# A change to a kernel

A Trainium2 kernel in raw Bass. Each change is traced through the code before it is run; then its result is given, and at the end why.

## The inputs

From the reference program:

~~~python
D_MODEL = 1024
BATCH = 1
SEQ = 1024
DEPTH = 1
RET_HEADS = 8
RET_QK = 64
RET_V = 64
RET_WIDTH = RET_HEADS * RET_V
DIFF_HEADS = 4
DIFF_QK = 64
DIFF_V = 2 * DIFF_QK
DIFF_WIDTH = DIFF_HEADS * DIFF_V
MIX_WIDTH = RET_WIDTH + DIFF_WIDTH
W_RQ = RET_HEADS * RET_QK
W_RK = RET_HEADS * RET_QK
W_RV = RET_WIDTH
W_RG = RET_WIDTH
W_DQ = DIFF_HEADS * 2 * DIFF_QK
W_DK = DIFF_HEADS * 2 * DIFF_QK
W_DV = DIFF_WIDTH
IN_WIDTH = W_RQ + W_RK + W_RV + W_RG + W_DQ + W_DK + W_DV
IN_SPLITS = (W_RQ, W_RQ + W_RK, W_RQ + W_RK + W_RV, W_RQ + W_RK + W_RV + W_RG,
             W_RQ + W_RK + W_RV + W_RG + W_DQ, W_RQ + W_RK + W_RV + W_RG + W_DQ + W_DK)
CHUNK = 128
Q_BLOCK = 128
ROPE_BASE = 10000.0
SUBLN_EPS = 1e-5
LN_EPS = 1e-5
N_EXPERTS = 16
N_GROUPS = 4
EXPERTS_PER_GROUP = N_EXPERTS // N_GROUPS
TOP_K = 2
D_EXPERT = 512
ALPHA = (2 * DEPTH) ** 0.25
BETA = (8 * DEPTH) ** -0.25
N_MOD = 6
kernel_name = 'hybrid_retention_diffattn_moe_deepnorm_adaln'
~~~

The reference program's inputs, by name, type and shape:

~~~text
x: float32 [1, 1024, 1024]
c: float32 [1, 1024]
w_ada: float32 [1, 1024, 6144]
b_ada: float32 [1, 6144]
w_in: float32 [1, 1024, 3584]
w_out: float32 [1, 1024, 1024]
lambda_q1: float32 [1, 64]
lambda_k1: float32 [1, 64]
lambda_q2: float32 [1, 64]
lambda_k2: float32 [1, 64]
diff_subln: float32 [1, 128]
ln_mix_g: float32 [1, 1024]
ln_mix_b: float32 [1, 1024]
ln_ffn_g: float32 [1, 1024]
ln_ffn_b: float32 [1, 1024]
router_w: float32 [1024, 16]
router_b: float32 [16]
w_gate: float32 [1, 16, 1024, 512]
w_up: float32 [1, 16, 1024, 512]
w_down: float32 [1, 16, 512, 1024]
~~~

## The kernel

This version passes the check below. Parts that the changes do not touch are left out, as marked.

~~~python
import math
from contextlib import ExitStack
import concourse.bass as bass
from concourse import mybir
P = 128
D = 1024
S = 1024
NT = S // P
KC = D // P
H = 512
RET_H, DH = 8, 64
PAIRS = RET_H // 2
DIFF_H = 4
NE, NG, EPG = 16, 4, 4
DE = 512
FK = DE // P
MAX_TILES = (2 * S + NE * (P - 1)) // P
IDX_TILES = MAX_TILES + 1
assert IDX_TILES == 1 << 5 and P == 1 << 7
ALPHA = 2.0 ** 0.25
YBUF = 4
EPS = 1e-5
NEG = -1e30
BIG = 8192.0
LAMBDA_INIT = 0.8 - 0.6 * math.exp(0.0)
CONST_PARTS = [("ident", P), ("causal", P), ("neg_mask", P), ("before", P), ("cos", NT * 32), ("sin", NT * 32),
               ("v_decay", RET_H), ("q_decay", RET_H), ("chunk_decay", PAIRS), ("lower", EPG * EPG), ("steps", NT - 1)]
CONST_AT = {}
# ... lines 29 to 32 left out
CONST_W = _at
RING = 3
RQ, RK, RV, RG, DQ, DK, DV = range(7)
BLOCKS = [("ada", 0), ("ada", 1), ("ada", 2), ("ada", 3), ("in", RQ), ("in", RK), ("ada", 6), ("in", RV), ("ada", 7),
          ("in", RG), ("ada", 8), ("in", DV), ("ada", 9), ("in", DQ), ("ada", 4), ("in", DK), ("ada", 5), ("ada", 10),
          ("ada", 11), ("out", 0), ("out", 1)]
ADA_ORDER = [b for k, b in BLOCKS if k == "ada"]
PROJ_ORDER = [b for k, b in BLOCKS if k == "in"]
def slot_use(kind, b):
    n = BLOCKS.index((kind, b))
    return n % RING, n // RING + 1
def build(nc, x, c, w_ada, b_ada, w_in, w_out, lq1, lk1, lq2, lk2, subln, mix_g, mix_b, ffn_g, ffn_b, router_w,
          router_b, w_gate, w_up, w_down, consts, token_ids, out):
    f32, i32 = mybir.dt.float32, mybir.dt.int32
    ALU, ACT, AX = mybir.AluOpType, mybir.ActivationFunctionType, mybir.AxisListType
    z_rows = nc.dram_tensor("z_rows", (S, D), f32)
    slot_ids = nc.dram_tensor("slot_ids", (IDX_TILES * P, 1), i32)
    y_rows = nc.dram_tensor("y_rows", (MAX_TILES * P, D), f32)
    w_ada_v = w_ada[0].rearrange("(p k) n -> p k n", k=KC)
    w_in_v = w_in[0].rearrange("(k p) n -> p k n", p=P)
    w_out_v = w_out[0].rearrange("(k p) n -> p k n", p=P)
    x_v = x[0].rearrange("(t p) d -> p t d", p=P)
    out_v = out[0].rearrange("(t p) d -> p t d", p=P)
    with ExitStack() as ctx:
        def sb(name, shape, dt=f32):
            return ctx.enter_context(nc.sbuf_tensor(name, shape, dt))
        def sem(name):
            return ctx.enter_context(nc.semaphore(name))
        ring = [sb(f"ring{i}", [P, KC, H]) for i in range(RING)]
        A = sb("region_a", [P, 8192])
        B = sb("region_b", [P, 8192])
        C = sb("region_c", [P, 8192])
        M = sb("region_m", [P, 8192])
        V = sb("region_v", [P, 4096])
        cst = sb("cst", [P, CONST_W])
        ones = sb("ones", [P, P])
        g2b = sb("g2b", [P, D])
        b12 = sb("b12", [12, H])
        modcol = sb("modcol", [P, 4, KC])
        rw = sb("rw", [P, KC, NE])
        small = sb("small", [P, 224])
        ts_i = sb("ts_i", [1, NE + 1], i32)
        def const(name):
            a, b = CONST_AT[name]
            return cst[:, a:b]
        ident = const("ident")
# ... lines 79 to 83 left out
        x1 = A[:].rearrange("p (t d) -> p t d", t=NT)
# ... lines 85 to 94 left out
        z = C[:, 5120:7168].rearrange("p (b d) -> p b d", b=2)
        mixT = [a.rearrange("p (k n) -> p k n", k=KC) for a in (C[:, 7168:8192], V[:, 3072:4096])]
        xg = C[:, 0:1024]
        hgT = C[:, 1024:2048].rearrange("p (k n) -> p k n", k=KC)
        sg = C[:, 2048:2560]
        he = C[:, 2560:3072]
        heT = C[:, 3072:3584].rearrange("p (k n) -> p k n", k=FK)
        yb = C[:, 3584:4608]
        idx_all = C[:, 4608:4608 + IDX_TILES].bitcast(i32)
        idx_cur = C[:, 4672:4673].bitcast(i32)
        tok_i = C[:, 4680:4680 + NT].bitcast(i32)
        rt = C[:, 4736:8192]
        ygath = B[:].rearrange("p (b j d) -> p b j d", b=YBUF, j=2)
        fin = M[:, 4096:8192].rearrange("p (b d) -> p b d", b=YBUF)
        ret_out = M[:, 0:4096].rearrange("p (t n) -> p t n", t=NT)
        dif_out = M[:, 4096:8192].rearrange("p (t n) -> p t n", t=NT)
        t1 = M[:, 4096:4608]
# ... lines 112 to 120 left out
        def cols(a, n):
            return small[:, a:a + n]
# ... lines 123 to 127 left out
        stat = cols(22, 24).rearrange("p (b n) -> p b n", b=2)
        aggr = cols(46, 4).rearrange("p (b n) -> p b n", b=2)
        l_rstd, l_std, l_nb = cols(50, 2), cols(52, 2), cols(146, 2)
# ... lines 131 to 145 left out
        psum = ctx.enter_context(nc.psum_tensor("psum", [P, 8, H], f32))
        def bank(i):
            return psum[:, i, :]
        def bank2(i):
            return psum[:, i:i + 2, :].rearrange("p b n -> p (b n)")
# ... lines 151 to 181 left out
        x1_ready, zvar, zstd, zrstd = (
            sem("x1_ready"), sem("zvar"), sem("zstd"), sem("zrstd"))
        z_ready, zT_done, h2_act, h2_dve = (
            sem("z_ready"), sem("zT_done"), sem("h2_act"), sem("h2_dve"))
        logits_done, lmax_ready, lexp_done, mask_ready = (
            sem("logits_done"), sem("lmax_ready"), sem("lexp_done"), sem("mask_ready"))
# ... lines 188 to 191 left out
        starts_ready, gathered, xgT_done, hg_stored = (
            sem("starts_ready"), sem("gathered"), sem("xgT_done"), sem("hg_stored"))
        gate_done, up_done, silu_done, he_ready = (
            sem("gate_done"), sem("up_done"), sem("silu_done"), sem("he_ready"))
        heT_done, heT_stored, y_done, y_stored = (
            sem("heT_done"), sem("heT_stored"), sem("y_done"), sem("y_stored"))
        y_out, yg_free, fvar, fstd = (
            sem("y_out"), sem("yg_free"), sem("fvar"), sem("fstd"))
# ... lines 200 to 205 left out
        passed = sem("passed")
# ... lines 207 to 209 left out
        s_done = [sem(f"s_done{i}") for i in range(2)]
        exp_done = [sem(f"exp_done{i}") for i in range(2)]
        xr_in = [sem(f"xr_in{i}") for i in range(2)]
        z_out = [sem(f"z_out{i}") for i in range(2)]
        w_ready = [[sem(f"w_ready{q}{j}") for j in range(3)] for q in range(2)]
        y_in = [[sem(f"y_in{b}{j}") for j in range(2)] for b in range(YBUF)]
        out_done = [sem(f"out_done{i}") for i in range(YBUF)]
        xn_inv = sem("xn_inv")
        x1_scaled, y1_scaled, gained, biased = sem("x1_scaled"), sem("y1_scaled"), sem("gained"), sem("biased")
        block = ctx.enter_context(nc.Block())
        exp_w = [[ring[0][:], B[:, 0:4096].rearrange("p (k n) -> p k n", k=KC),
                  B[:, 4096:8192].rearrange("p (k n) -> p k n", k=FK)],
                 [ring[1][:], ring[2][:], M[:, 0:4096].rearrange("p (k n) -> p k n", k=FK)]]
        def bc(ap, shape, at):
            for d in at:
                ap = ap.unsqueeze(d)
            return ap.broadcast_to(shape)
        def wait_nonzero(engine, semaphore, count):
            if count > 0:
                engine.wait_ge(semaphore, count)
        def keys(qb):
            return (qb + 1) * P
        def mod_bank(b):
            return bank(2 if b in (0, 1, 2, 3, 6, 7, 8, 9, 4) else 7)
        def used_up(kind, b):
            if kind == "ada":
                return mod_done, ADA_ORDER.index(b) + 1
            if kind == "in":
                return proj_done, NT * (PROJ_ORDER.index(b) + 1)
            return o_done, NT
        @block.sync
        def _(sp):
            for n, (kind, b) in enumerate(BLOCKS):
                s, _ = slot_use(kind, b)
                if n >= RING:
                    sp.wait_ge(*used_up(*BLOCKS[n - RING]))
                src = {"ada": w_ada_v, "in": w_in_v, "out": w_out_v}[kind][:, :, b * H:(b + 1) * H]
                sp.dma_start(ring[s][:], src).then_inc(slot_loaded[s], 16)
            def load_expert(e, q):
                gate = w_gate[0][bass.ds(e, 1)].rearrange("o (k p) n -> p (o k) n", p=P)
                up = w_up[0][bass.ds(e, 1)].rearrange("o (k p) n -> p (o k) n", p=P)
                down = w_down[0][bass.ds(e, 1)].rearrange("o (k p) n -> p (o k) n", p=P)
                for j, src in enumerate((gate, up, down)):
                    sp.dma_start(exp_w[q][j], src).then_inc(w_ready[q][j], 16)
            sp.wait_ge(mod_done, len(ADA_ORDER))
            sp.wait_ge(s_done[1], NT * DIFF_H)
            load_expert(0, 0)
            sp.wait_ge(o_done, NT)
            load_expert(1, 1)
            sp.wait_ge(starts_ready, 1)
            with sp.Fori(1, NE // 2) as i:
                for q in range(2):
                    end = sp.value_load(ts_i[0:1, bass.ds(i * 2 + (q - 1), 1)], min_val=1, max_val=MAX_TILES)
                    sp.wait_ge(y_done, end + 1)
                    load_expert(i * 2 + q, q)
            for t in range(NT):
                sp.wait_ge(biased, t + 1)
                sp.dma_start(out_v[:, t], fin[:, t % YBUF]).then_inc(out_done[t % YBUF], 16)
            for b in range(YBUF):
                sp.wait_ge(out_done[b], 16 * NT // YBUF)
        @block.gpsimd
        def _(pool):
# ... lines 272 to 308 left out
            pool.wait_ge(ids_out, 16 * 2 * NT)
            pool.dma_start(idx_all, slot_ids.ap().rearrange("(p g) o -> p (g o)", p=P)).then_inc(ids_in, 16)
            pool.wait_ge(ids_in, 16)
            pool.wait_ge(starts_ready, 1)
            total = pool.value_load(ts_i[0:1, NE:NE + 1], min_val=NE, max_val=MAX_TILES)
            with pool.Fori(0, total + 1) as g:
                pool.wait_ge(xgT_done, g + 1)
                pool.tensor_copy(idx_cur, idx_all[:, bass.ds(g, 1)]).then_inc(idx_ready, 1)
                pool.wait_ge(idx_ready, g + 1)
                pool.sem_inc(passed, 1)
                pool.indirect_dma_start(xg, None, z_rows.ap(),
                                        bass.IndirectOffsetOnAxis(ap=idx_cur, axis=0)).then_inc(gathered, 16)
                pool.wait_ge(gathered, g * 16 + 16)
            pool.dma_start(ln_g, ffn_g[0].partition_broadcast(P)).then_inc(ffn_in, 16)
            pool.dma_start(ln_b, ffn_b[0].partition_broadcast(P)).then_inc(ffn_in, 16)
            pool.wait_ge(y_out, total * 16 + 16)
            pool.sem_inc(passed, 1)
            def gain(t):
                pool.wait_ge(fn_ready, t + 1)
                pool.tensor_tensor(fin[:, t % YBUF], fin[:, t % YBUF], ln_g, ALU.mult).then_inc(gained, 1)
            for t in range(NT):
                if t >= YBUF:
                    pool.wait_ge(yg_free, t - YBUF + 1)
                for j in range(2):
                    pool.indirect_dma_start(ygath[:, t % YBUF, j], None, y_rows.ap(),
# ... lines 334 to 342 left out
        def _(act):
# ... lines 344 to 369 left out
            def from_projection(g, dst, func=ACT.Copy, scale=1.0):
                act.wait_ge(proj_done, g + 1)
                nc.scalar.activation(dst, bank(g % 2), func, scale=scale).then_inc(proj_free[g % 2], 1)
# ... lines 373 to 410 left out
            def store_mixT(t):
                act.wait_ge(mixT_done, t + 1)
                if t >= 2:
                    act.wait_ge(o_done, t - 1)
                nc.scalar.activation(mixT[t % 2], bank2(0).rearrange("p (k n) -> p k n", k=KC), ACT.Copy
                                     ).then_inc(mixT_stored, 1)
# ... lines 417 to 429 left out
            def renormed(t):
                b = t % 2
                act.wait_ge(zvar, t + 1)
                nc.scalar.activation(z_std[:, b:b + 1], z_aggr[:, b, 1:2], ACT.Sqrt, bias=eps_c).then_inc(zstd, 1)
                act.wait_ge(zrstd, t + 1)
                if t >= 2:
                    act.wait_ge(z_out[b], 16 * (t // 2))
                    act.wait_ge(zT_done, t - 1)
                nc.scalar.activation(z[:, b], x1[:, t], ACT.Identity, scale=z_rstd[:, b:b + 1], bias=z_nb[:, b:b + 1]
                                     ).then_inc(z_ready, 1)
                act.wait_ge(z_ready, t + 1)
                nc.scalar.activation(x1[:, t], x1[:, t], ACT.Copy, scale=ALPHA).then_inc(x1_scaled, 1)
                act.dma_start(z_rows.ap()[t * P:(t + 1) * P, :], z[:, b]).then_inc(z_out[b], 16)
            def modulated(t):
                act.wait_ge(zT_done, t + 1)
                wait_nonzero(act, logits_done, t)
                for k in range(4):
                    last = nc.scalar.activation(h2T[:, k], bank(4)[:, k * P:(k + 1) * P], ACT.Identity,
                                                scale=modcol[:, 3, k:k + 1], bias=modcol[:, 2, k:k + 1])
                last.then_inc(h2_act, 1)
            store_mixT(0)
            for t in range(NT + 2):
                if t + 1 < NT:
                    store_mixT(t + 1)
                if t >= 2:
                    modulated(t - 2)
# ... lines 456 to 458 left out
                    renormed(t - 1)
            act.wait_ge(lmax_ready, 1)
            nc.scalar.activation(r_exp, r_exp, ACT.Exp).then_inc(lexp_done, 1)
            act.wait_ge(starts_ready, 1)
            total = act.value_load(ts_i[0:1, NE:NE + 1], min_val=NE, max_val=MAX_TILES)
            def modulate_gathered():
                for k in range(KC):
                    last = nc.scalar.activation(hgT[:, k], bank2(2)[:, k * P:(k + 1) * P], ACT.Identity,
                                                scale=modcol[:, 3, k:k + 1], bias=modcol[:, 2, k:k + 1])
                last.then_inc(hg_stored, 1)
            act.sem_inc(silu_done, 1)
            act.sem_inc(y_out, 16)
            act.wait_ge(xgT_done, 2)
            modulate_gathered()
            with act.Fori(0, total) as g:
                act.wait_ge(gate_done, g + 1)
                act.wait_ge(he_ready, g + 1)
                nc.scalar.activation(sg, bank(0), ACT.Silu).then_inc(silu_done, 1)
                act.wait_ge(xgT_done, g + 3)
                modulate_gathered()
                act.wait_ge(y_stored, g + 2)
                act.dma_start(y_rows.ap()[bass.ds(g * P, P), :], yb).then_inc(y_out, 16)
            def weigh(t):
                y1 = ygath[:, t % YBUF, 1]
                act.wait_ge(y_in[t % YBUF][1], 16 * (t // YBUF + 1))
                nc.scalar.activation(y1, y1, ACT.Copy, scale=gates[:, 1, t:t + 1]).then_inc(y1_scaled, 1)
            weigh(0)
            for t in range(NT):
                b = t % 2
                if t + 1 < NT:
                    weigh(t + 1)
                act.wait_ge(fvar, t + 1)
                nc.scalar.activation(l_std[:, b:b + 1], aggr[:, b, 1:2], ACT.Sqrt, bias=eps_c).then_inc(fstd, 1)
                act.wait_ge(frstd, t + 1)
                if t >= YBUF:
                    act.wait_ge(out_done[t % YBUF], 16 * (t // YBUF))
                nc.scalar.activation(fin[:, t % YBUF], x1[:, t], ACT.Identity, scale=l_rstd[:, b:b + 1],
                                     bias=l_nb[:, b:b + 1]).then_inc(fn_ready, 1)
        @block.vector
        def _(dve):
            steps = [0]
            def link(ins):
                steps[0] += 1
                ins.then_inc(dve_step, 1)
                dve.wait_ge(dve_step, steps[0])
            def mark(ins):
                steps[0] += 1
                ins.then_inc(dve_step, 1)
            def wait_marks():
                dve.wait_ge(dve_step, steps[0])
            def statistics(src, st, ag, ready):
                mark(nc.vector.bn_stats(st[:, 0:6], src[:, 0:H]))
                mark(nc.vector.bn_stats(st[:, 6:12], src[:, H:D]))
                wait_marks()
                nc.vector.bn_aggr(ag, st.rearrange("p (s n) -> p s n", s=2)).then_inc(ready, 1)
            def invert(sd, ag, rs, nb, ready):
                link(nc.vector.reciprocal(rs, sd))
                nc.vector.tensor_scalar(nb, ag[:, 0:1], rs, -1.0, ALU.mult, ALU.mult).then_inc(ready, 1)
# ... lines 517 to 696 left out
            def mix(t):
                o = dif_out[:, t].rearrange("p (h e) -> p h e", h=DIFF_H)
                link(nc.vector.tensor_tensor(o, o, bc(ssq[:, t * DIFF_H:(t + 1) * DIFF_H], [P, DIFF_H, P], (2,)), ALU.mult))
                nc.vector.tensor_tensor(o, o, bc(subg[:], [P, DIFF_H, P], (1,)), ALU.mult).then_inc(mix_ready, 1)
# ... lines 701 to 711 left out
            def renormed(t):
                b = t % 2
                dve.wait_ge(x1_ready, t + 1)
                statistics(x1[:, t], z_stat[:, b], z_aggr[:, b], zvar)
                dve.wait_ge(zstd, t + 1)
                invert(z_std[:, b:b + 1], z_aggr[:, b], z_rstd[:, b:b + 1], z_nb[:, b:b + 1], zrstd)
            def modulated(t):
                dve.wait_ge(zT_done, t + 1)
                wait_nonzero(dve, logits_done, t)
                for k in range(4, KC):
                    last = nc.vector.tensor_scalar(h2T[:, k], bank(5)[:, (k - 4) * P:(k - 3) * P],
                                                   modcol[:, 3, k:k + 1], modcol[:, 2, k:k + 1], ALU.mult, ALU.add)
                last.then_inc(h2_dve, 1)
            mix(0)
            mix(1)
            for t in range(NT + 2):
                if t + 2 < NT:
                    mix(t + 2)
                if t >= 2:
                    modulated(t - 2)
                if t < NT:
                    mixed(t)
                if 1 <= t <= NT:
                    renormed(t - 1)
            dve.wait_ge(logits_done, NT)
            dve.wait_ge(z_out[0], 16 * NT // 2)
            dve.wait_ge(z_out[1], 16 * NT // 2)
# ... lines 739 to 799 left out
            link(nc.vector.tensor_single_scalar(id_at[:], slot_i[:], 7, ALU.logical_shift_right))
            link(nc.vector.tensor_scalar(id_low, slot_i[:], P - 1, 5, ALU.bitwise_and, ALU.logical_shift_left))
            nc.vector.tensor_tensor(id_at[:], id_at[:], id_low, ALU.bitwise_or).then_inc(slots_ready, 1)
            dve.wait_ge(starts_ready, 1)
            total = dve.value_load(ts_i[0:1, NE:NE + 1], min_val=NE, max_val=MAX_TILES)
            for buffer_free in (he_ready, heT_stored, y_stored):
                dve.sem_inc(buffer_free, 1)
            with dve.Fori(0, total) as g:
                dve.wait_ge(silu_done, g + 2)
                dve.wait_ge(up_done, g + 1)
                dve.wait_ge(heT_done, g + 1)
                nc.vector.tensor_tensor(he, sg, bank(1), ALU.mult).then_inc(he_ready, 1)
                dve.wait_ge(heT_done, g + 2)
                dve.wait_ge(y_done, g + 1)
                nc.vector.tensor_copy(heT, bank(4).rearrange("p (k n) -> p k n", k=FK)).then_inc(heT_stored, 1)
                dve.wait_ge(y_done, g + 2)
                dve.wait_ge(y_out, g * 16 + 16)
                nc.vector.tensor_tensor(yb, bank2(5), g2b[:], ALU.mult).then_inc(y_stored, 1)
            def last_norm(t):
                b = t % 2
                dve.wait_ge(fstd, t + 1)
                invert(l_std[:, b:b + 1], aggr[:, b], l_rstd[:, b:b + 1], l_nb[:, b:b + 1], frstd)
            def bias(t):
                dve.wait_ge(gained, t + 1)
                nc.vector.tensor_tensor(fin[:, t % YBUF], fin[:, t % YBUF], ln_b, ALU.add).then_inc(biased, 1)
            dve.wait_ge(x1_scaled, NT)
            for t in range(NT):
                b, yb_t = t % 2, t % YBUF
                dve.wait_ge(y_in[yb_t][0], 16 * (t // YBUF + 1))
                dve.wait_ge(y1_scaled, t + 1)
                link(nc.vector.scalar_tensor_tensor(out=ygath[:, yb_t, 1], in0=ygath[:, yb_t, 0],
                                                    scalar=gates[:, 0, t:t + 1], in1=ygath[:, yb_t, 1],
                                                    op0=ALU.mult, op1=ALU.add))
                nc.vector.tensor_tensor(x1[:, t], x1[:, t], ygath[:, yb_t, 1], ALU.add).then_inc(yg_free, 1)
                dve.wait_ge(yg_free, t + 1)
                statistics(x1[:, t], stat[:, b], aggr[:, b], fvar)
                last_norm(t)
                if t >= 2:
                    bias(t - 2)
# ... lines 839 to 841 left out
        def _(pe):
# ... lines 843 to 1041 left out
            pe.wait_ge(mask_ready, 1)
            mm(bank(0)[:, 0:NT * NE], const("before"), r_mask, start=True, stop=True)
            mm(bank(1)[:, 0:NT * NE], ones[:], r_mask, start=True, stop=True).then_inc(count_done, 1)
            def turn_gathered(done):
                pe.wait_ge(gathered, done * 16 + 16)
                pe.wait_ge(hg_stored, done)
                for k in range(KC):
                    last = tr(bank2(2)[:, k * P:(k + 1) * P], xg[:, k * P:(k + 1) * P], ident)
                last.then_inc(xgT_done, 1)
            pe.wait_ge(slots_ready, 1)
            pe.wait_ge(o_free, NT)
            pe.wait_ge(av_free, NT)
            for buffer_free in (xgT_done, heT_done, y_done):
                pe.sem_inc(buffer_free, 1)
            turn_gathered(0)
            with pe.Fori(0, NE // 2) as i:
                for q in range(2):
                    first = pe.value_load(ts_i[0:1, bass.ds(i * 2 + q, 1)], min_val=0, max_val=MAX_TILES)
                    end = pe.value_load(ts_i[0:1, bass.ds(i * 2 + (q + 1), 1)], min_val=1, max_val=MAX_TILES)
                    for j in range(3):
                        pe.wait_ge(w_ready[q][j], i * 16 + 16)
                    pe.sem_inc(passed, 1)
                    w_g, w_u, w_d = exp_w[q]
                    with pe.Fori(first, end) as g:
                        pe.wait_ge(hg_stored, g + 1)
                        pe.wait_ge(silu_done, g + 1)
                        for k in range(KC):
                            last = mm(bank(0), hgT[:, k], w_g[:, k, :], start=(k == 0), stop=(k == KC - 1))
                        last.then_inc(gate_done, 1)
                        pe.wait_ge(he_ready, g + 1)
                        for k in range(KC):
                            last = mm(bank(1), hgT[:, k], w_u[:, k, :], start=(k == 0), stop=(k == KC - 1))
                        last.then_inc(up_done, 1)
                        turn_gathered(g + 1)
                        pe.wait_ge(he_ready, g + 2)
                        pe.wait_ge(heT_stored, g + 1)
                        for k in range(FK):
                            last = tr(bank(4)[:, k * P:(k + 1) * P], he[:, k * P:(k + 1) * P], ident)
                        last.then_inc(heT_done, 1)
                        pe.wait_ge(heT_stored, g + 2)
                        pe.wait_ge(y_stored, g + 1)
                        for half in range(2):
                            for k in range(FK):
                                last = mm(bank(5 + half), heT[:, k], w_d[:, k, half * H:(half + 1) * H],
                                          start=(k == 0), stop=(k == FK - 1))
                        last.then_inc(y_done, 1)
def table_of_constants():
    import numpy as np
    p = np.arange(P)
    inv = (np.float32(1.0) / np.float32(10000.0) ** (np.arange(0, DH, 2, dtype=np.float32) / np.float32(DH))).astype(np.float32)
    angle = (np.arange(S, dtype=np.float32)[:, None] * inv[None, :]).astype(np.float32).astype(np.float64)
    gamma = 1.0 - 2.0 ** (-5.0 - np.arange(RET_H))
    by_tile = lambda a: a.reshape(NT, P, 32).transpose(1, 0, 2).reshape(P, NT * 32)
    pair_head = 2 * np.arange(PAIRS)[None, :] + (p // DH)[:, None]
    parts = {
        "ident": np.eye(P),
        "causal": p[:, None] <= p[None, :],
        "neg_mask": np.where(p[None, :] <= p[:, None], 0.0, NEG),
        "before": p[:, None] < p[None, :],
        "cos": by_tile(np.cos(angle)),
        "sin": by_tile(np.sin(angle)),
        "v_decay": gamma[None, :] ** -(p[:, None] + 1.0),
        "q_decay": gamma[None, :] ** (p[:, None] + 1.0) * DH ** -0.5,
        "chunk_decay": gamma[pair_head] ** float(P),
        "lower": np.tile((np.arange(EPG)[None, :] < np.arange(EPG)[:, None]).reshape(1, -1), (P, 1)),
        "steps": np.tile(P * np.arange(1, NT)[None, :], (P, 1)),
    }
    return np.ascontiguousarray(np.concatenate([np.asarray(parts[n], np.float32) for n, _ in CONST_PARTS], axis=1))
_INS = ["x", "c", "w_ada", "b_ada", "w_in", "w_out", "lambda_q1", "lambda_k1", "lambda_q2", "lambda_k2", "diff_subln",
        "ln_mix_g", "ln_mix_b", "ln_ffn_g", "ln_ffn_b", "router_w", "router_b", "w_gate", "w_up", "w_down"]
def kernel(**inputs):
# ... lines 1113 to 1119 left out
    for name in _INS + ["consts", "token_ids"]:
        a = np.ascontiguousarray(inputs[name] if name in inputs else tables[name])
        arrays[f"in_{name}"] = a
        args.append(nc.dram_tensor(f"in_{name}", a.shape, mybir.dt.from_np(a.dtype), kind="ExternalInput").ap())
    out = nc.dram_tensor("out", (1, S, D), mybir.dt.float32, kind="ExternalOutput").ap()
# ... lines 1125 to 1128 left out
~~~

## The check

Each version is built for the chip and then run in the instruction-level simulator with its race detector on. The run must end, and the outputs must be finite and agree with the reference within bounds. A version can fail by a data race, a semaphore race, a deadlock, NaN or inf, wrong values, a read of memory that it has not written, or a refusal by the build. The simulator fills memory that was never written with NaN and refuses most reads of bytes that still belong to an earlier tile.

## Change 1, to the kernel above

~~~diff
--- before.py
+++ after.py
@@ -22,6 +22,7 @@
 EPS = 1e-5
 NEG = -1e30
 BIG = 8192.0
+QUARTERS = 4
 LAMBDA_INIT = 0.8 - 0.6 * math.exp(0.0)
 CONST_PARTS = [("ident", P), ("causal", P), ("neg_mask", P), ("before", P), ("cos", NT * 32), ("sin", NT * 32),
                ("v_decay", RET_H), ("q_decay", RET_H), ("chunk_decay", PAIRS), ("lower", EPG * EPG), ("steps", NT - 1)]
@@ -43,10 +44,11 @@
     return n % RING, n // RING + 1
 def build(nc, x, c, w_ada, b_ada, w_in, w_out, lq1, lk1, lq2, lk2, subln, mix_g, mix_b, ffn_g, ffn_b, router_w,
           router_b, w_gate, w_up, w_down, consts, token_ids, out):
-    f32, i32 = mybir.dt.float32, mybir.dt.int32
+    f32, f32r, i32 = mybir.dt.float32, mybir.dt.float32r, mybir.dt.int32
     ALU, ACT, AX = mybir.AluOpType, mybir.ActivationFunctionType, mybir.AxisListType
     z_rows = nc.dram_tensor("z_rows", (S, D), f32)
     slot_ids = nc.dram_tensor("slot_ids", (IDX_TILES * P, 1), i32)
+    x1_rows = nc.dram_tensor("x1_rows", (S, D), f32)
     y_rows = nc.dram_tensor("y_rows", (MAX_TILES * P, D), f32)
     w_ada_v = w_ada[0].rearrange("(p k) n -> p k n", k=KC)
     w_in_v = w_in[0].rearrange("(k p) n -> p k n", p=P)
@@ -58,12 +60,26 @@
             return ctx.enter_context(nc.sbuf_tensor(name, shape, dt))
         def sem(name):
             return ctx.enter_context(nc.semaphore(name))
-        ring = [sb(f"ring{i}", [P, KC, H]) for i in range(RING)]
-        A = sb("region_a", [P, 8192])
-        B = sb("region_b", [P, 8192])
-        C = sb("region_c", [P, 8192])
-        M = sb("region_m", [P, 8192])
-        V = sb("region_v", [P, 4096])
+        start_of = {}
+        def region(name, shape):
+            t = sb(name, shape)
+            start_of[name] = nc.sbuf_base - 4 * math.prod(shape[1:])
+            return t
+        ring = [region(f"ring{i}", [P, KC, H]) for i in range(RING)]
+        A = region("region_a", [P, 8192])
+        B = region("region_b", [P, 8192])
+        C = region("region_c", [P, 8192])
+        M = region("region_m", [P, 8192])
+        V = region("region_v", [P, 4096])
+        def f32r_in(name, where, at, n):
+            return nc.alloc_sbuf_tensor_at(name, [P, n], f32r, offset=start_of[where] + 4 * at)
+        gate_w = [[f32r_in(f"gate{q}_{n}", w, at, 4096) for n, at in (("hi", a0), ("lo", a1))]
+                  for q, (w, a0, a1) in enumerate((("region_b", 0, 4096), ("ring1", 0, 4096)))]
+        up_w = [f32r_in(f"up_{n}", "region_m", at, 4096) for n, at in (("hi", 0), ("lo", 4096))]
+        down_w = [f32r_in(f"down_{n}", "region_a", at, 4096) for n, at in (("hi", 0), ("lo", 4096))]
+        hg_parts = [f32r_in(f"hg_{n}", "region_c", at, D) for n, at in (("hi", 2048), ("lo", 3072))]
+        heT_parts = [f32r_in(f"heT_{n}", "region_c", at, DE) for n, at in (("hi", 5120), ("lo", 5632))]
+        raw = [ring[0][:].rearrange("p k n -> p (k n)"), V[:]]
         cst = sb("cst", [P, CONST_W])
         ones = sb("ones", [P, P])
         g2b = sb("g2b", [P, D])
@@ -95,17 +111,17 @@
         z = C[:, 5120:7168].rearrange("p (b d) -> p b d", b=2)
         mixT = [a.rearrange("p (k n) -> p k n", k=KC) for a in (C[:, 7168:8192], V[:, 3072:4096])]
         xg = C[:, 0:1024]
-        hgT = C[:, 1024:2048].rearrange("p (k n) -> p k n", k=KC)
-        sg = C[:, 2048:2560]
-        he = C[:, 2560:3072]
-        heT = C[:, 3072:3584].rearrange("p (k n) -> p k n", k=FK)
-        yb = C[:, 3584:4608]
-        idx_all = C[:, 4608:4608 + IDX_TILES].bitcast(i32)
-        idx_cur = C[:, 4672:4673].bitcast(i32)
-        tok_i = C[:, 4680:4680 + NT].bitcast(i32)
-        rt = C[:, 4736:8192]
-        ygath = B[:].rearrange("p (b j d) -> p b j d", b=YBUF, j=2)
-        fin = M[:, 4096:8192].rearrange("p (b d) -> p b d", b=YBUF)
+        hgf = C[:, 1024:2048].rearrange("p (k n) -> p k n", k=KC)
+        sg = C[:, 4096:4608]
+        he = C[:, 4608:5120]
+        yb = C[:, 6144:7168]
+        idx_all = C[:, 7168:7168 + IDX_TILES].bitcast(i32)
+        idx_cur = C[:, 7232:7233].bitcast(i32)
+        tok_i = C[:, 7240:7240 + NT].bitcast(i32)
+        rt = C[:, 4736:7168]
+        x1_end = B[:].rearrange("p (t d) -> p t d", t=NT)
+        ygath = M[:].rearrange("p (b j d) -> p b j d", b=YBUF, j=2)
+        fin = A[:, 0:4096].rearrange("p (b d) -> p b d", b=YBUF)
         ret_out = M[:, 0:4096].rearrange("p (t n) -> p t n", t=NT)
         dif_out = M[:, 4096:8192].rearrange("p (t n) -> p t n", t=NT)
         t1 = M[:, 4096:4608]
@@ -211,15 +227,24 @@
         exp_done = [sem(f"exp_done{i}") for i in range(2)]
         xr_in = [sem(f"xr_in{i}") for i in range(2)]
         z_out = [sem(f"z_out{i}") for i in range(2)]
-        w_ready = [[sem(f"w_ready{q}{j}") for j in range(3)] for q in range(2)]
+        raw_in = [sem(f"raw_in{i}") for i in range(2)]
+        hi_ready, lo_ready = sem("hi_ready"), sem("lo_ready")
+        hg_full, hg_hi_ready, heT_hi_ready = sem("hg_full"), sem("hg_hi_ready"), sem("heT_hi_ready")
+        x1_out, x1_in = sem("x1_out"), sem("x1_in")
         y_in = [[sem(f"y_in{b}{j}") for j in range(2)] for b in range(YBUF)]
         out_done = [sem(f"out_done{i}") for i in range(YBUF)]
         xn_inv = sem("xn_inv")
         x1_scaled, y1_scaled, gained, biased = sem("x1_scaled"), sem("y1_scaled"), sem("gained"), sem("biased")
         block = ctx.enter_context(nc.Block())
-        exp_w = [[ring[0][:], B[:, 0:4096].rearrange("p (k n) -> p k n", k=KC),
-                  B[:, 4096:8192].rearrange("p (k n) -> p k n", k=FK)],
-                 [ring[1][:], ring[2][:], M[:, 0:4096].rearrange("p (k n) -> p k n", k=FK)]]
+        def quarter(k):
+            return slice(k * 1024, (k + 1) * 1024)
+        def block_no(i, q, j):
+            return i * 6 + (3 * q + j)
+        def split_count(i, q, j, quarters):
+            return block_no(i, q, j) * QUARTERS + quarters
+        def raw_count(i, q, j):
+            n = 3 * q + j
+            return n % 2, i * 48 + 16 * (n // 2 + 1)
         def bc(ap, shape, at):
             for d in at:
                 ap = ap.unsqueeze(d)
@@ -245,23 +270,31 @@
                     sp.wait_ge(*used_up(*BLOCKS[n - RING]))
                 src = {"ada": w_ada_v, "in": w_in_v, "out": w_out_v}[kind][:, :, b * H:(b + 1) * H]
                 sp.dma_start(ring[s][:], src).then_inc(slot_loaded[s], 16)
-            def load_expert(e, q):
-                gate = w_gate[0][bass.ds(e, 1)].rearrange("o (k p) n -> p (o k) n", p=P)
-                up = w_up[0][bass.ds(e, 1)].rearrange("o (k p) n -> p (o k) n", p=P)
-                down = w_down[0][bass.ds(e, 1)].rearrange("o (k p) n -> p (o k) n", p=P)
-                for j, src in enumerate((gate, up, down)):
-                    sp.dma_start(exp_w[q][j], src).then_inc(w_ready[q][j], 16)
+            def load_raw(e, j, parity):
+                src = (w_gate, w_up, w_down)[j][0][bass.ds(e, 1)].rearrange("o (k p) n -> p (o k) n", p=P)
+                dst = raw[parity].rearrange("p (k n) -> p k n", k=FK if j == 2 else KC)
+                sp.dma_start(dst, src).then_inc(raw_in[parity], 16)
             sp.wait_ge(mod_done, len(ADA_ORDER))
-            sp.wait_ge(s_done[1], NT * DIFF_H)
-            load_expert(0, 0)
+            load_raw(0, 0, 0)
+            sp.wait_ge(x1_ready, NT)
             sp.wait_ge(o_done, NT)
-            load_expert(1, 1)
+            sp.wait_ge(logits_done, NT)
+            load_raw(0, 1, 1)
+            sp.wait_ge(lo_ready, QUARTERS)
+            load_raw(0, 2, 0)
+            with sp.Fori(0, NE // 2 - 1) as i:
+                for q in (1, 2):
+                    for j in range(3):
+                        sp.wait_ge(lo_ready, split_count(i, q, j - 2, QUARTERS))
+                        load_raw(i * 2 + q, j, (3 * q + j) % 2)
+            for j in range(3):
+                sp.wait_ge(lo_ready, split_count(NE // 2 - 1, 1, j - 2, QUARTERS))
+                load_raw(NE - 1, j, (3 * (NE - 1) + j) % 2)
             sp.wait_ge(starts_ready, 1)
-            with sp.Fori(1, NE // 2) as i:
-                for q in range(2):
-                    end = sp.value_load(ts_i[0:1, bass.ds(i * 2 + (q - 1), 1)], min_val=1, max_val=MAX_TILES)
-                    sp.wait_ge(y_done, end + 1)
-                    load_expert(i * 2 + q, q)
+            last_start = sp.value_load(ts_i[0:1, NE - 1:NE], min_val=1, max_val=MAX_TILES)
+            sp.wait_ge(x1_out, 16 * NT)
+            sp.wait_ge(y_done, last_start + 1)
+            sp.dma_start(x1_end, x1_rows.ap().rearrange("(t p) d -> p t d", p=P)).then_inc(x1_in, 16)
             for t in range(NT):
                 sp.wait_ge(biased, t + 1)
                 sp.dma_start(out_v[:, t], fin[:, t % YBUF]).then_inc(out_done[t % YBUF], 16)
@@ -319,6 +352,7 @@
                 pool.indirect_dma_start(xg, None, z_rows.ap(),
                                         bass.IndirectOffsetOnAxis(ap=idx_cur, axis=0)).then_inc(gathered, 16)
                 pool.wait_ge(gathered, g * 16 + 16)
+            pool.wait_ge(lo_ready, 3 * NE * QUARTERS)
             pool.dma_start(ln_g, ffn_g[0].partition_broadcast(P)).then_inc(ffn_in, 16)
             pool.dma_start(ln_b, ffn_b[0].partition_broadcast(P)).then_inc(ffn_in, 16)
             pool.wait_ge(y_out, total * 16 + 16)
@@ -440,6 +474,8 @@
                 act.wait_ge(z_ready, t + 1)
                 nc.scalar.activation(x1[:, t], x1[:, t], ACT.Copy, scale=ALPHA).then_inc(x1_scaled, 1)
                 act.dma_start(z_rows.ap()[t * P:(t + 1) * P, :], z[:, b]).then_inc(z_out[b], 16)
+                act.wait_ge(x1_scaled, t + 1)
+                act.dma_start(x1_rows.ap()[t * P:(t + 1) * P, :], x1[:, t]).then_inc(x1_out, 16)
             def modulated(t):
                 act.wait_ge(zT_done, t + 1)
                 wait_nonzero(act, logits_done, t)
@@ -447,8 +483,15 @@
                     last = nc.scalar.activation(h2T[:, k], bank(4)[:, k * P:(k + 1) * P], ACT.Identity,
                                                 scale=modcol[:, 3, k:k + 1], bias=modcol[:, 2, k:k + 1])
                 last.then_inc(h2_act, 1)
+            def split_hi(dst, parity, quarters):
+                for k in quarters:
+                    nc.scalar.activation(dst[:, quarter(k)], raw[parity][:, quarter(k)], ACT.Copy).then_inc(hi_ready, 1)
             store_mixT(0)
             for t in range(NT + 2):
+                if t == 2:
+                    act.wait_ge(raw_in[0], 16)
+                if 2 <= t < 2 + QUARTERS:
+                    split_hi(gate_w[0][0], 0, [t - 2])
                 if t + 1 < NT:
                     store_mixT(t + 1)
                 if t >= 2:
@@ -459,25 +502,56 @@
                     renormed(t - 1)
             act.wait_ge(lmax_ready, 1)
             nc.scalar.activation(r_exp, r_exp, ACT.Exp).then_inc(lexp_done, 1)
-            act.wait_ge(starts_ready, 1)
-            total = act.value_load(ts_i[0:1, NE:NE + 1], min_val=NE, max_val=MAX_TILES)
             def modulate_gathered():
                 for k in range(KC):
-                    last = nc.scalar.activation(hgT[:, k], bank2(2)[:, k * P:(k + 1) * P], ACT.Identity,
-                                                scale=modcol[:, 3, k:k + 1], bias=modcol[:, 2, k:k + 1])
-                last.then_inc(hg_stored, 1)
-            act.sem_inc(silu_done, 1)
-            act.sem_inc(y_out, 16)
-            act.wait_ge(xgT_done, 2)
-            modulate_gathered()
-            with act.Fori(0, total) as g:
+                    last = nc.scalar.activation(hg_parts[0][:, k * P:(k + 1) * P], bank2(2)[:, k * P:(k + 1) * P],
+                                                ACT.Identity, scale=modcol[:, 3, k:k + 1], bias=modcol[:, 2, k:k + 1])
+                last.then_inc(hg_hi_ready, 1)
+            def expert_tile(g, first=None, i=None, q=None):
+                if first is not None:
+                    parity, loaded = raw_count(i, q, 1)
+                    act.wait_ge(raw_in[parity], loaded)
+                    act.wait_ge(up_done, first + 1)
+                    split_hi(up_w[0], parity, range(QUARTERS))
                 act.wait_ge(gate_done, g + 1)
                 act.wait_ge(he_ready, g + 1)
                 nc.scalar.activation(sg, bank(0), ACT.Silu).then_inc(silu_done, 1)
+                if first is not None:
+                    parity, loaded = raw_count(i, q, 2)
+                    act.wait_ge(raw_in[parity], loaded)
+                    act.wait_ge(y_done, first + 1)
+                    split_hi(down_w[0], parity, range(QUARTERS))
+                act.wait_ge(heT_done, g + 2)
+                act.wait_ge(y_done, g + 1)
+                nc.scalar.activation(heT_parts[0][:], bank(4), ACT.Copy).then_inc(heT_hi_ready, 1)
                 act.wait_ge(xgT_done, g + 3)
                 modulate_gathered()
+                if first is not None:
+                    def split_next_gate():
+                        parity, loaded = raw_count(i, q, 3)
+                        act.wait_ge(raw_in[parity], loaded)
+                        split_hi(gate_w[1 - q][0], parity, range(QUARTERS))
+                    if q == 0:
+                        split_next_gate()
+                    else:
+                        with act.If(i < NE // 2 - 1):
+                            split_next_gate()
                 act.wait_ge(y_stored, g + 2)
                 act.dma_start(y_rows.ap()[bass.ds(g * P, P), :], yb).then_inc(y_out, 16)
+            act.wait_ge(starts_ready, 1)
+            act.sem_inc(silu_done, 1)
+            act.sem_inc(y_out, 16)
+            act.wait_ge(x1_out, 16 * NT)
+            act.wait_ge(xgT_done, 2)
+            modulate_gathered()
+            with act.Fori(0, NE // 2) as i:
+                for q in range(2):
+                    first = act.value_load(ts_i[0:1, bass.ds(i * 2 + q, 1)], min_val=0, max_val=MAX_TILES - 1)
+                    end = act.value_load(ts_i[0:1, bass.ds(i * 2 + (q + 1), 1)], min_val=1, max_val=MAX_TILES)
+                    expert_tile(first, first, i, q)
+                    with act.If(first + 1 < end):
+                        with act.Fori(first + 1, end) as g:
+                            expert_tile(g)
             def weigh(t):
                 y1 = ygath[:, t % YBUF, 1]
                 act.wait_ge(y_in[t % YBUF][1], 16 * (t // YBUF + 1))
@@ -492,7 +566,7 @@
                 act.wait_ge(frstd, t + 1)
                 if t >= YBUF:
                     act.wait_ge(out_done[t % YBUF], 16 * (t // YBUF))
-                nc.scalar.activation(fin[:, t % YBUF], x1[:, t], ACT.Identity, scale=l_rstd[:, b:b + 1],
+                nc.scalar.activation(fin[:, t % YBUF], x1_end[:, t], ACT.Identity, scale=l_rstd[:, b:b + 1],
                                      bias=l_nb[:, b:b + 1]).then_inc(fn_ready, 1)
         @block.vector
         def _(dve):
@@ -722,9 +796,16 @@
                     last = nc.vector.tensor_scalar(h2T[:, k], bank(5)[:, (k - 4) * P:(k - 3) * P],
                                                    modcol[:, 3, k:k + 1], modcol[:, 2, k:k + 1], ALU.mult, ALU.add)
                 last.then_inc(h2_dve, 1)
+            def split_lo(parts, parity, count):
+                for k in range(QUARTERS) if callable(count) else [count]:
+                    dve.wait_ge(hi_ready, count(k) if callable(count) else k + 1)
+                    nc.vector.tensor_tensor(parts[1][:, quarter(k)], raw[parity][:, quarter(k)],
+                                            parts[0][:, quarter(k)].bitcast(f32), ALU.subtract).then_inc(lo_ready, 1)
             mix(0)
             mix(1)
             for t in range(NT + 2):
+                if 2 <= t < 2 + QUARTERS:
+                    split_lo(gate_w[0], 0, t - 2)
                 if t + 2 < NT:
                     mix(t + 2)
                 if t >= 2:
@@ -800,21 +881,54 @@
             link(nc.vector.tensor_single_scalar(id_at[:], slot_i[:], 7, ALU.logical_shift_right))
             link(nc.vector.tensor_scalar(id_low, slot_i[:], P - 1, 5, ALU.bitwise_and, ALU.logical_shift_left))
             nc.vector.tensor_tensor(id_at[:], id_at[:], id_low, ALU.bitwise_or).then_inc(slots_ready, 1)
-            dve.wait_ge(starts_ready, 1)
-            total = dve.value_load(ts_i[0:1, NE:NE + 1], min_val=NE, max_val=MAX_TILES)
-            for buffer_free in (he_ready, heT_stored, y_stored):
-                dve.sem_inc(buffer_free, 1)
-            with dve.Fori(0, total) as g:
+            def modulate_gathered(g):
+                for k in range(KC):
+                    last = nc.vector.tensor_scalar(hgf[:, k], bank2(2)[:, k * P:(k + 1) * P],
+                                                   modcol[:, 3, k:k + 1], modcol[:, 2, k:k + 1], ALU.mult, ALU.add)
+                last.then_inc(hg_full, 1)
+                dve.wait_ge(hg_full, g + 1)
+                dve.wait_ge(hg_hi_ready, g + 1)
+                nc.vector.tensor_tensor(hg_parts[1][:].rearrange("p (k n) -> p k n", k=KC), hgf,
+                                        hg_parts[0][:].bitcast(f32).rearrange("p (k n) -> p k n", k=KC), ALU.subtract
+                                        ).then_inc(hg_stored, 1)
+            def expert_tile(g, first=None, i=None, q=None):
+                if first is not None:
+                    for j, parts in ((1, up_w), (2, down_w)):
+                        split_lo(parts, raw_count(i, q, j)[0], lambda k: split_count(i, q, j, k + 1))
                 dve.wait_ge(silu_done, g + 2)
-                dve.wait_ge(up_done, g + 1)
+                dve.wait_ge(up_done, g + 2)
                 dve.wait_ge(heT_done, g + 1)
                 nc.vector.tensor_tensor(he, sg, bank(1), ALU.mult).then_inc(he_ready, 1)
-                dve.wait_ge(heT_done, g + 2)
-                dve.wait_ge(y_done, g + 1)
-                nc.vector.tensor_copy(heT, bank(4).rearrange("p (k n) -> p k n", k=FK)).then_inc(heT_stored, 1)
+                dve.wait_ge(heT_hi_ready, g + 1)
+                nc.vector.tensor_tensor(heT_parts[1][:], bank(4), heT_parts[0][:].bitcast(f32), ALU.subtract
+                                        ).then_inc(heT_stored, 1)
+                dve.wait_ge(xgT_done, g + 3)
+                dve.wait_ge(hg_stored, g + 1)
+                modulate_gathered(g + 1)
+                if first is not None:
+                    def split_next_gate():
+                        split_lo(gate_w[1 - q], raw_count(i, q, 3)[0], lambda k: split_count(i, q, 3, k + 1))
+                    if q == 0:
+                        split_next_gate()
+                    else:
+                        with dve.If(i < NE // 2 - 1):
+                            split_next_gate()
                 dve.wait_ge(y_done, g + 2)
                 dve.wait_ge(y_out, g * 16 + 16)
                 nc.vector.tensor_tensor(yb, bank2(5), g2b[:], ALU.mult).then_inc(y_stored, 1)
+            dve.wait_ge(starts_ready, 1)
+            for buffer_free in (he_ready, heT_stored, y_stored):
+                dve.sem_inc(buffer_free, 1)
+            dve.wait_ge(xgT_done, 2)
+            modulate_gathered(0)
+            with dve.Fori(0, NE // 2) as i:
+                for q in range(2):
+                    first = dve.value_load(ts_i[0:1, bass.ds(i * 2 + q, 1)], min_val=0, max_val=MAX_TILES - 1)
+                    end = dve.value_load(ts_i[0:1, bass.ds(i * 2 + (q + 1), 1)], min_val=1, max_val=MAX_TILES)
+                    expert_tile(first, first, i, q)
+                    with dve.If(first + 1 < end):
+                        with dve.Fori(first + 1, end) as g:
+                            expert_tile(g)
             def last_norm(t):
                 b = t % 2
                 dve.wait_ge(fstd, t + 1)
@@ -822,7 +936,7 @@
             def bias(t):
                 dve.wait_ge(gained, t + 1)
                 nc.vector.tensor_tensor(fin[:, t % YBUF], fin[:, t % YBUF], ln_b, ALU.add).then_inc(biased, 1)
-            dve.wait_ge(x1_scaled, NT)
+            dve.wait_ge(x1_in, 16)
             for t in range(NT):
                 b, yb_t = t % 2, t % YBUF
                 dve.wait_ge(y_in[yb_t][0], 16 * (t // YBUF + 1))
@@ -830,9 +944,9 @@
                 link(nc.vector.scalar_tensor_tensor(out=ygath[:, yb_t, 1], in0=ygath[:, yb_t, 0],
                                                     scalar=gates[:, 0, t:t + 1], in1=ygath[:, yb_t, 1],
                                                     op0=ALU.mult, op1=ALU.add))
-                nc.vector.tensor_tensor(x1[:, t], x1[:, t], ygath[:, yb_t, 1], ALU.add).then_inc(yg_free, 1)
+                nc.vector.tensor_tensor(x1_end[:, t], x1_end[:, t], ygath[:, yb_t, 1], ALU.add).then_inc(yg_free, 1)
                 dve.wait_ge(yg_free, t + 1)
-                statistics(x1[:, t], stat[:, b], aggr[:, b], fvar)
+                statistics(x1_end[:, t], stat[:, b], aggr[:, b], fvar)
                 last_norm(t)
                 if t >= 2:
                     bias(t - 2)
@@ -1042,49 +1156,62 @@
             pe.wait_ge(mask_ready, 1)
             mm(bank(0)[:, 0:NT * NE], const("before"), r_mask, start=True, stop=True)
             mm(bank(1)[:, 0:NT * NE], ones[:], r_mask, start=True, stop=True).then_inc(count_done, 1)
-            def turn_gathered(done):
-                pe.wait_ge(gathered, done * 16 + 16)
-                pe.wait_ge(hg_stored, done)
-                for k in range(KC):
+            def turn_gathered(part):
+                for k in range(part * 4, part * 4 + 4):
                     last = tr(bank2(2)[:, k * P:(k + 1) * P], xg[:, k * P:(k + 1) * P], ident)
-                last.then_inc(xgT_done, 1)
+                if part == 1:
+                    last.then_inc(xgT_done, 1)
+            def split_products(out_bank, left, right, steps, n, at=0, before_step=None):
+                for k in range(steps):
+                    if before_step:
+                        before_step(k)
+                    here, cols_k = slice(k * P, (k + 1) * P), slice(k * n + at, k * n + at + H)
+                    mm(out_bank, left[0][:, here], right[0][:, cols_k], start=(k == 0), stop=False)
+                    mm(out_bank, left[0][:, here], right[1][:, cols_k], start=False, stop=False)
+                    last = mm(out_bank, left[1][:, here], right[0][:, cols_k], start=False, stop=(k == steps - 1))
+                return last
+            def expert_tile(g, q, first=None, i=None):
+                def weights_split(j):
+                    def wait(k):
+                        if first is not None and k % 2 == 0:
+                            pe.wait_ge(lo_ready, split_count(i, q, j, k // 2 + 1))
+                    return wait
+                pe.wait_ge(hg_stored, g + 1)
+                pe.wait_ge(silu_done, g + 1)
+                split_products(bank(0), hg_parts, gate_w[q], KC, H, before_step=weights_split(0)).then_inc(gate_done, 1)
+                pe.wait_ge(he_ready, g + 1)
+                split_products(bank(1), hg_parts, up_w, KC, H, before_step=weights_split(1)).then_inc(up_done, 1)
+                pe.wait_ge(gathered, g * 16 + 32)
+                turn_gathered(0)
+                pe.wait_ge(he_ready, g + 2)
+                pe.wait_ge(heT_stored, g + 1)
+                for k in range(FK):
+                    last = tr(bank(4)[:, k * P:(k + 1) * P], he[:, k * P:(k + 1) * P], ident)
+                last.then_inc(heT_done, 1)
+                turn_gathered(1)
+                if first is not None:
+                    pe.wait_ge(lo_ready, split_count(i, q, 2, QUARTERS))
+                pe.wait_ge(heT_stored, g + 2)
+                pe.wait_ge(y_stored, g + 1)
+                for half in range(2):
+                    last = split_products(bank(5 + half), heT_parts, down_w, FK, D, at=half * H)
+                last.then_inc(y_done, 1)
             pe.wait_ge(slots_ready, 1)
             pe.wait_ge(o_free, NT)
             pe.wait_ge(av_free, NT)
-            for buffer_free in (xgT_done, heT_done, y_done):
+            for buffer_free in (xgT_done, up_done, heT_done, y_done):
                 pe.sem_inc(buffer_free, 1)
+            pe.wait_ge(gathered, 16)
             turn_gathered(0)
+            turn_gathered(1)
             with pe.Fori(0, NE // 2) as i:
                 for q in range(2):
-                    first = pe.value_load(ts_i[0:1, bass.ds(i * 2 + q, 1)], min_val=0, max_val=MAX_TILES)
+                    first = pe.value_load(ts_i[0:1, bass.ds(i * 2 + q, 1)], min_val=0, max_val=MAX_TILES - 1)
                     end = pe.value_load(ts_i[0:1, bass.ds(i * 2 + (q + 1), 1)], min_val=1, max_val=MAX_TILES)
-                    for j in range(3):
-                        pe.wait_ge(w_ready[q][j], i * 16 + 16)
-                    pe.sem_inc(passed, 1)
-                    w_g, w_u, w_d = exp_w[q]
-                    with pe.Fori(first, end) as g:
-                        pe.wait_ge(hg_stored, g + 1)
-                        pe.wait_ge(silu_done, g + 1)
-                        for k in range(KC):
-                            last = mm(bank(0), hgT[:, k], w_g[:, k, :], start=(k == 0), stop=(k == KC - 1))
-                        last.then_inc(gate_done, 1)
-                        pe.wait_ge(he_ready, g + 1)
-                        for k in range(KC):
-                            last = mm(bank(1), hgT[:, k], w_u[:, k, :], start=(k == 0), stop=(k == KC - 1))
-                        last.then_inc(up_done, 1)
-                        turn_gathered(g + 1)
-                        pe.wait_ge(he_ready, g + 2)
-                        pe.wait_ge(heT_stored, g + 1)
-                        for k in range(FK):
-                            last = tr(bank(4)[:, k * P:(k + 1) * P], he[:, k * P:(k + 1) * P], ident)
-                        last.then_inc(heT_done, 1)
-                        pe.wait_ge(heT_stored, g + 2)
-                        pe.wait_ge(y_stored, g + 1)
-                        for half in range(2):
-                            for k in range(FK):
-                                last = mm(bank(5 + half), heT[:, k], w_d[:, k, half * H:(half + 1) * H],
-                                          start=(k == 0), stop=(k == FK - 1))
-                        last.then_inc(y_done, 1)
+                    expert_tile(first, q, first, i)
+                    with pe.If(first + 1 < end):
+                        with pe.Fori(first + 1, end) as g:
+                            expert_tile(g, q)
 def table_of_constants():
     import numpy as np
     p = np.arange(P)
~~~

### Trace

1. Hunks in order.
 - QUARTERS=4, `f32r`, DRAM `x1_rows`.
 - `region` records start bytes. f32r tensors are placed: gate_w[0] on B, gate_w[1] on ring1+ring2, up_w on M, down_w on A, hg_parts C 2048–4095, heT_parts C 5120–6143. `raw` = ring0 and V.
 - C re-laid: hgf 1024, sg 4096, he 4608, yb 6144, idx_all 7168, idx_cur 7232, tok_i 7240, rt 4736–7167. x1_end on B, ygath on M, fin on A.
 - Semaphores: w_ready goes; raw_in, hi_ready, lo_ready, hg_full, hg_hi_ready, heT_hi_ready, x1_out, x1_in come. Count helpers.
 - SP: raw loads, then the x1_end load. Pool: wait on `lo_ready`.
 - ACT: x1 store, hi splits, new expert tiles. DVE: lo splits, second modulation, x1_end. PE: three products per step, turning in halves.

2. Block counts. Block n = 6i+3q+j = 3e+j. ACT splits gate 0, then per expert up, down, next gate, so n rises by one each time. After gate 0, hi_ready is 4; DVE waits k+1 = 1..4. Expert 0 up: `split_count(0,0,1,k+1)` = 5..8; down 9..12; next gate (j=3) 13..16. The last, e=15 down: n=47, 192 = `3 * NE * QUARTERS`. Gate split is skipped at i=7, q=1 by both engines' `If`. The counts agree.

3. Raw buffers. Block n lies in raw[n%2], and its load waits `split_count(i, q, j - 2, QUARTERS)` = 4(n-1), the end of block n-2. In the loop q=1,2 and i=0..6 give e=1..14; the tail gives e=15, (42+3+j-2)*4+4. Loaded count: n=6 gives parity 0, 48i+64, the fourth even load. Middle, i=3, q=1, j=0: n=3, parity 1, 144+32=176, the eleventh odd load (block 21): correct. One load at a time is in flight per raw_in, because each waits for the split of its predecessor.

4. Is ring0 free at `load_raw(0, 0, 0)`? Its last block is n=18, ("ada", 11); `sp.wait_ge(mod_done, len(ADA_ORDER))` covers it. V: waits x1_ready, o_done, logits_done at NT. mixT[1] is consumed by o_done; the other tenants of V are in left-out lines.

5. The removed SP wait `s_done[1]` guarded B. Now ACT writes B at t=2. It sits after `exps` in ACT's stream (partly left out) and after `store_mixT(0)`, which needs PE's turn of mixed rows. The visible order suggests all scores are finished; the left-out lines of `exps` decide it and are not guessed.

6. Startup cycle? DVE at t=2 waits hi_ready 1, produced by ACT at the start of its t=2. ACT's t=1 needs mixT_done 3 (from mix(2), DVE t=0) and zvar 1 (DVE t=1). Neither needs DVE t=2. ACT t=3 needs zvar 2 and mix(3), both before DVE t=3. No cycle.

7. Expert tile, g=0. Initial values: silu_done, he_ready, heT_stored, y_stored, up_done, heT_done, y_done 1, y_out 16, xgT_done 1+1 after the first turning. PE: hg_stored 1, silu_done 1, lo_ready 4 → gate_done 1. ACT: up split (up_done 1), gate_done 1 → silu_done 2; down split (y_done 1). DVE: lo of up and down, silu_done 2, up_done 2, heT_done 1 → he_ready 2. PE transposes he → heT_done 2, turns the second half → xgT_done 3. ACT heT hi (heT_done 2, y_done 1), DVE heT lo → heT_stored 2; PE y → y_done 2; DVE yb → y_stored 2; ACT stores. DVE waits the down split before `he`, while ACT's down split follows Silu, which needs gate and an earlier `he_ready` count, not this tile's `he`: no cycle.

8. Next gate split: it needs block n+3 loaded, whose SP wait is the up block's lo, already done by DVE in this tile. gate_w[1-q] was last read by the previous expert, finished before this tile's gate_done. ACT's up hi waits `up_done, first + 1`, its down hi `y_done, first + 1`: the preceding expert's last product. The later tiles take the same counts with g; `If(first + 1 < end)` covers one-tile experts.

9. Gather tail: Pool gathers 0..total; PE at g=total-1 waits (total+1)*16, ACT xgT_done total+2 = 1+(total+1). xg is overwritten only after xgT_done, which follows both halves in PE order; the Trainium skill's TensorE page states that MATMULs complete in program order.

10. Buffers against PE: hg hi and lo are rewritten after xgT_done g+3, later in PE order than the up products. hgf has `hg_full` and `hg_stored` waits. Banks 2 and 3 are rewritten only after hg_stored g+1, which follows both readers. Bank 4: DVE reads after heT_hi_ready, so after ACT.

11. Banks 2–3 again: ACT reads them after xgT_done g+3, and DVE reads them after xgT_done g+3 and hg_stored g+1. Does anything order the two reads? DVE waits `hg_hi_ready` only after its eight reads. Nothing does. The Trainium skill's PSUM page says that ScalarE-read with VectorE-read of one bank × quadrant raises PSUM_COLLISION. Both only read, so no value depends on their order; whether the check's detector counts a pair of reads is not shown. This stays an open hazard.

12. Overlay of rt: he, heT and yb now cover 4736–7167, which the earlier layout kept apart. Do routing results that live to the end sit there? The definitions are in left-out lines; `small` holds much of the state, but this is not settled. rt also shrinks from 3456 to 2432 words, with its cuts unseen.

13. x1: ACT waits x1_scaled t+1 before the store; x1_out total 128 is awaited by ACT before any write to A, and by SP. x1_end goes to B after `y_done, last_start + 1`, that is all tiles of experts 0..14; expert 15 uses ring1/ring2. DVE waits x1_in 16; ACT's read follows frstd. ygath on M follows y_out at total*16+16. fin on A follows the last y products through the same wait.

14. Operands: DVE subtracts from at most one PSUM input; all SBUF inputs start at partition 0; ring1 plus ring2 are 4096 words each, contiguous if allocated in turn; outputs stay at 512 columns, within one bank; groups start at k=0 only, with no second open group in a bank.

15. Forecast: counts and hand-overs close. The riskiest access is the pair of unordered reads of banks 2–3 by ACT and DVE; the write side is closed by `pe.wait_ge(hg_stored, g + 1)`, while the read pair could be flagged as a bank conflict. Next comes the overlay of rt. With values independent of the read order, a pass is somewhat likelier than B.

Verdict before the run: it passes the check (chance of passing: 57 in 100).

### Result

The version failed with a data race.

~~~text
PsumBankConflict: PSUM bank conflict (core 0): Activation READ(psum) and the earlier DVE READ(psum) both use PSUM bank 2, partitions 0-31, and nothing orders them: the earlier instruction is DVE instruction #823 and engine Activation is only synchronized with DVE instructions through #819.
Prior Instruction I-3080 : DVE TensorScalarPtr out=[dt.float32@region_c_set+1408:[[8192, 128], [1, 128]]] in=[dt.float32@psum_set+1408:[[4096, 128], [1, 128]], dt.float32@modcol_set+27:[[32, 128], [1, 1]], dt.float32@modcol_set+19:[[32, 128], [1, 1]]] op0=AluOpType.mult reverse0=False op1=AluOpType.add reverse1=False apply_transpose=False is_tensor_scalar_addr=False is_scalar_tensor_tensor=False is_tensor_tensor_scan=False negate_second_output=False 
Current Instruction I-1170 : ACT Activation wait:S[xgT_done]>=2 out=[dt.float32r@hg_hi_57_set:[[1024, 128], [1, 128]]] in=[dt.float32@psum_set+1024:[[4096, 128], [1, 128]], dt.float32@modcol_set+16:[[32, 128], [1, 1]], dt.float32@modcol_set+24:[[32, 128], [1, 1]], 0] func=ActivationFunctionType.Identity 
~~~

## Trying a fix

Step 11 found this: `dve.wait_ge(hg_hi_ready, g + 1)` follows DVE's eight reads. DVE #823 read `psum_set+1408` and Activation I-1170 reads `psum_set+1024`, both bank 2; Activation knows DVE only through #819. Moving that existing wait ahead of the reads supplies the order.

~~~diff
--- before.py
+++ after.py
@@ -883,4 +883,5 @@
             nc.vector.tensor_tensor(id_at[:], id_at[:], id_low, ALU.bitwise_or).then_inc(slots_ready, 1)
             def modulate_gathered(g):
+                dve.wait_ge(hg_hi_ready, g + 1)
                 for k in range(KC):
                     last = nc.vector.tensor_scalar(hgf[:, k], bank2(2)[:, k * P:(k + 1) * P],
@@ -888,5 +889,4 @@
                 last.then_inc(hg_full, 1)
                 dve.wait_ge(hg_full, g + 1)
-                dve.wait_ge(hg_hi_ready, g + 1)
                 nc.vector.tensor_tensor(hg_parts[1][:].rearrange("p (k n) -> p k n", k=KC), hgf,
                                         hg_parts[0][:].bitcast(f32).rearrange("p (k n) -> p k n", k=KC), ALU.subtract
~~~

ACT's eight reads now precede DVE's. ACT's next reads follow `xgT_done`, which PE raises only after `hg_stored`, so the reverse pair is ordered too. ACT reaches its `hg_hi_ready` increment without needing anything DVE does after the moved wait, so no cycle appears and no count changes. The remaining risk is a fault the stop hid, chiefly the overlay of `rt` by `he`, `heT_parts` and `yb`, whose tenants are in left-out lines. Chance of passing: 79 in 100.

The patched version passed the check.

The pass confirms that the moved wait orders both engines' reads of the two banks and closes no cycle; the patched version was not run on a chip. It cures the fault, adding no semaphore or count. It gives up the overlap of DVE's modulation with ACT's, also where the two would read different banks. The reverse order, ACT waiting on `hg_full` before its reads, is another place. The run reported no fault in `rt`'s overlay, but its tenants are in left-out lines, so the printed code does not show what orders them.

## Why change 1 failed

The deciding rule is on the Trainium skill's PSUM page: two engines on one bank × quadrant at once collide, reads against reads included, so a shared wait on `xgT_done` is not enough. Before the change, ACT alone read the gathered transposes in `bank2(2)`.

A run on a chip would go wrong where the reads overlap: that page reports `PSUM_COLLISION` on 20 of 20 executes, with readers mostly getting wrong data.

The trace in hindsight. Step 11 reached the same pair of reads, in the tile's calls rather than the calls before the loops, and answered "Nothing does", then stopped at "whether the check's detector counts a pair of reads is not shown" and argued that "no value depends on their order". Step 15 ranked it below a pass on that ground.

The argument about values fails: the PSUM page that the step cites says that colliding reads return wrong data, so values do depend on the overlap. That the detector's rule was not shown was true, but it was no ground for a pass: the result reports a PSUM bank conflict as a data race. The printed code also showed the habit of keeping the engines apart: `modulated` gives ACT `bank(4)` and DVE `bank(5)`, and DVE's read of bank 4 waits for `heT_hi_ready`.

The counts in steps 2, 3, 7, 8 and 9 recount correctly. The second suspicion, the overlay of rt in step 12, is not what the check reports: the patched version leaves that layout alone and passes.

To carry over. When a change gives a second engine its own access to a PSUM bank that one engine used to evacuate, look for a wait, or a chain of waits, between the two engines' accesses wherever they share a 32-partition quadrant of that bank; a shared wait on the producer does not order them, and a pair of reads collides too.
